# GLA mixer: gate projection moved to split reduced-width fp32 matmuls, and the state and output matmuls reordered around their PSUM banks

A Trainium2 kernel in Tile, reviewed for correctness before it was run.

## The reference

~~~python
import math
import jax, jax.numpy as jnp
from jax import lax
import numpy as np
D_MODEL = 1024
BATCH = 1
SEQ = 256
DEPTH = 2
PLE_DIM = 256
ROPE_THETA = 500000.0
NORM_EPS = 1e-6
Q_BLOCK = 128
DA_HEADS = 4
DA_DQK = 64
DA_DV = 2 * DA_DQK
DA_ROT = DA_DQK // 4
SSD_HEADS = 8
SSD_HEADDIM = 64
SSD_DINNER = SSD_HEADS * SSD_HEADDIM
SSD_GROUPS = 2
SSD_DSTATE = 128
SSD_CONV = 4
SSD_CHUNK = 128
SSD_CONV_DIM = SSD_DINNER + 2 * SSD_GROUPS * SSD_DSTATE
GLA_HEADS = 4
GLA_DK = 64
GLA_DV = 128
GLA_GATE_RANK = 16
GLA_GATE_NORMALIZER = 16.0
GLA_CHUNK = 64
DA_WIDTH = DA_HEADS * DA_DV
GLA_WIDTH = GLA_HEADS * GLA_DV
MIX_WIDTH = DA_WIDTH + SSD_DINNER + GLA_WIDTH
D_FF = -(-8 * D_MODEL // (3 * 256)) * 256
IN_SIZES = (
    DA_HEADS * 2 * DA_DQK,
    DA_HEADS * 2 * DA_DQK,
    DA_WIDTH,
    SSD_DINNER,
    SSD_CONV_DIM,
    SSD_HEADS,
    GLA_HEADS * GLA_DK,
    GLA_HEADS * GLA_DK,
    GLA_WIDTH,
    GLA_WIDTH,
    GLA_GATE_RANK,
)
IN_COLS = sum(IN_SIZES)
IN_SPLITS = tuple(int(v) for v in np.cumsum(IN_SIZES)[:-1])
kernel_name = 'hymba_style_diffattn_ssd_gla_trunk'
def rms_norm(x, gain):
    xf = x.astype(jnp.float32)
    y = xf * lax.rsqrt(jnp.mean(xf * xf, axis=-1, keepdims=True) + NORM_EPS)
    return (y * gain.astype(jnp.float32)).astype(x.dtype)
def rope_tables(positions):
    inv_freq = ROPE_THETA ** (-jnp.arange(0, DA_ROT, 2, dtype=jnp.float32) / DA_ROT)
    ang = positions.astype(jnp.float32)[..., None] * inv_freq
    return jnp.cos(ang), jnp.sin(ang)
def partial_rope(x, cos, sin):
    half = DA_ROT // 2
    x1 = x[..., :half].astype(jnp.float32)
    x2 = x[..., half:DA_ROT].astype(jnp.float32)
    c = cos[:, :, None, :]
    s = sin[:, :, None, :]
    r1 = (x1 * c - x2 * s).astype(x.dtype)
    r2 = (x2 * c + x1 * s).astype(x.dtype)
    return jnp.concatenate([r1, r2, x[..., DA_ROT:]], axis=-1)
def diff_attention(q, k, v, positions, g_q, g_k, lq1, lk1, lq2, lk2, g_sub, lambda_init):
    B, S = q.shape[:2]
    q = rms_norm(q.reshape(B, S, DA_HEADS * 2, DA_DQK), g_q)
    k = rms_norm(k.reshape(B, S, DA_HEADS * 2, DA_DQK), g_k)
    v = v.reshape(B, S, DA_HEADS, DA_DV)
    cos, sin = rope_tables(positions)
    q = partial_rope(q, cos, sin).reshape(B, S, DA_HEADS, 2, DA_DQK)
    k = partial_rope(k, cos, sin).reshape(B, S, DA_HEADS, 2, DA_DQK)
    lam = (jnp.exp(jnp.sum(lq1.astype(jnp.float32) * lk1.astype(jnp.float32)))
           - jnp.exp(jnp.sum(lq2.astype(jnp.float32) * lk2.astype(jnp.float32)))
           + lambda_init)
    scale = DA_DQK ** -0.5
    n_blk = S // Q_BLOCK
    qb = q.reshape(B, n_blk, Q_BLOCK, DA_HEADS, 2, DA_DQK).transpose(1, 0, 2, 3, 4, 5)
    key_idx = jnp.arange(S)
    def one_block(args):
        qi, bi = args
        s = jnp.einsum('bqhcd,bkhcd->bhcqk', qi, k,
                       preferred_element_type=jnp.float32) * scale
        q_idx = bi * Q_BLOCK + jnp.arange(Q_BLOCK)
        causal = key_idx[None, :] <= q_idx[:, None]
        s = jnp.where(causal, s, -jnp.inf)
        pr = jax.nn.softmax(s, axis=-1)
        attn = pr[:, :, 0] - lam * pr[:, :, 1]
        return jnp.einsum('bhqk,bkhd->bqhd', attn.astype(v.dtype), v)
    out = lax.map(one_block, (qb, jnp.arange(n_blk)))
    out = out.transpose(1, 0, 2, 3, 4).reshape(B, S, DA_HEADS, DA_DV)
    out = rms_norm(out, g_sub) * (1.0 - lambda_init)
    return out.reshape(B, S, DA_WIDTH)
def ssd_mixer(z, xbc, dt_raw, conv_w, conv_b, dt_bias, a_log, d_skip, g_norm):
    B, S = z.shape[:2]
    G, R, P, N, L = SSD_GROUPS, SSD_HEADS // SSD_GROUPS, SSD_HEADDIM, SSD_DSTATE, SSD_CHUNK
    nc = S // L
    xbc = lax.conv_general_dilated(
        xbc, conv_w[:, None, :], window_strides=(1,), padding=[(SSD_CONV - 1, 0)],
        dimension_numbers=('NWC', 'WIO', 'NWC'), feature_group_count=SSD_CONV_DIM) + conv_b
    xbc = jax.nn.silu(xbc)
    xs, bs, cs = jnp.split(xbc, [SSD_DINNER, SSD_DINNER + G * N], axis=-1)
    dt = jax.nn.softplus(dt_raw.astype(jnp.float32) + dt_bias.astype(jnp.float32))
    a = -jnp.exp(a_log.astype(jnp.float32))
    xh = xs.astype(jnp.float32).reshape(B, nc, L, G, R, P)
    xdt = xh * dt.reshape(B, nc, L, G, R)[..., None]
    bm = bs.astype(jnp.float32).reshape(B, nc, L, G, N)
    cm = cs.astype(jnp.float32).reshape(B, nc, L, G, N)
    cum = jnp.cumsum((dt * a).reshape(B, nc, L, G, R), axis=2)
    seg = cum[:, :, :, None] - cum[:, :, None, :]
    causal = jnp.tril(jnp.ones((L, L), dtype=bool))[:, :, None, None]
    decay = jnp.exp(jnp.where(causal, seg, -jnp.inf))
    cb = jnp.einsum('bclgn,bcsgn->bclsg', cm, bm)
    y_diag = jnp.einsum('bclsgr,bcsgrp->bclgrp', cb[..., None] * decay, xdt)
    decay_to_end = jnp.exp(cum[:, :, -1:] - cum)
    states = jnp.einsum('bclgn,bclgrp->bcgrpn', bm, xdt * decay_to_end[..., None])
    chunk_decay = jnp.exp(cum[:, :, -1])
    def step(h, inp):
        st, dec = inp
        return dec[..., None, None] * h + st, h
    h0 = jnp.zeros((B, G, R, P, N), jnp.float32)
    _, prev = lax.scan(step, h0, (states.transpose(1, 0, 2, 3, 4, 5),
                                  chunk_decay.transpose(1, 0, 2, 3)))
    prev = prev.transpose(1, 0, 2, 3, 4, 5)
    y_off = jnp.einsum('bclgn,bcgrpn->bclgrp', cm, prev) * jnp.exp(cum)[..., None]
    y = y_diag + y_off + d_skip.astype(jnp.float32).reshape(G, R)[:, :, None] * xh
    y = y.reshape(B, S, SSD_DINNER) * jax.nn.silu(z.astype(jnp.float32))
    y = rms_norm(y.reshape(B, S, G, SSD_DINNER // G), g_norm.reshape(G, SSD_DINNER // G))
    return y.reshape(B, S, SSD_DINNER).astype(z.dtype)
def gla_mixer(q, k, v, g_out, gate_lr, w_gate2, b_gate, g_norm):
    B, S = q.shape[:2]
    H, DK, DV, L = GLA_HEADS, GLA_DK, GLA_DV, GLA_CHUNK
    nc = S // L
    gk = jax.nn.log_sigmoid((gate_lr @ w_gate2 + b_gate).astype(jnp.float32)) / GLA_GATE_NORMALIZER
    qf = q.astype(jnp.float32).reshape(B, nc, L, H, DK) * (DK ** -0.5)
    kf = k.astype(jnp.float32).reshape(B, nc, L, H, DK)
    vf = v.astype(jnp.float32).reshape(B, nc, L, H, DV)
    bcum = jnp.cumsum(gk.reshape(B, nc, L, H, DK), axis=2)
    q_dec = qf * jnp.exp(bcum)
    k_inv = kf * jnp.exp(-bcum)
    att = jnp.einsum('bclhd,bcshd->bchls', q_dec, k_inv)
    att = jnp.where(jnp.tril(jnp.ones((L, L), dtype=bool)), att, 0.0)
    o_intra = jnp.einsum('bchls,bcshv->bclhv', att, vf)
    k_end = kf * jnp.exp(bcum[:, :, -1:] - bcum)
    states = jnp.einsum('bclhd,bclhv->bchdv', k_end, vf)
    chunk_decay = jnp.exp(bcum[:, :, -1])
    def step(st_prev, inp):
        st, dec = inp
        return dec[..., None] * st_prev + st, st_prev
    s0 = jnp.zeros((B, H, DK, DV), jnp.float32)
    _, prev = lax.scan(step, s0, (states.transpose(1, 0, 2, 3, 4),
                                  chunk_decay.transpose(1, 0, 2, 3)))
    prev = prev.transpose(1, 0, 2, 3, 4)
    o_inter = jnp.einsum('bclhd,bchdv->bclhv', q_dec, prev)
    o = (o_intra + o_inter).reshape(B, S, H, DV)
    o = rms_norm(o, g_norm) * jax.nn.silu(g_out.astype(jnp.float32).reshape(B, S, H, DV))
    return o.reshape(B, S, GLA_WIDTH).astype(q.dtype)
def setup_inputs(seed: int = 0) -> dict:
    key = jax.random.key(seed)
    ks = iter(jax.random.split(key, 48))
    def nrm(shape, scale):
        return jax.random.normal(next(ks), shape, jnp.float32) * scale
    def gain(shape):
        return 1.0 + nrm(shape, 0.02)
    x = nrm((BATCH, SEQ, D_MODEL), 1.0)
    p = nrm((DEPTH, BATCH, SEQ, PLE_DIM), 1.0)
    positions = jnp.broadcast_to(jnp.arange(SEQ, dtype=jnp.int32)[None, :], (BATCH, SEQ))
    dt0 = jnp.exp(jax.random.uniform(next(ks), (DEPTH, SSD_HEADS), jnp.float32)
                  * (math.log(0.1) - math.log(0.001)) + math.log(0.001))
    ssd_dt_bias = dt0 + jnp.log(-jnp.expm1(-dt0))
    ssd_a_log = jnp.log(jax.random.uniform(next(ks), (DEPTH, SSD_HEADS), jnp.float32,
                                           minval=1.0, maxval=16.0))
    return {
        'x': x,
        'p': p,
        'positions': positions,
        'attn_norm': gain((DEPTH, D_MODEL)),
        'w_in': nrm((DEPTH, D_MODEL, IN_COLS), D_MODEL ** -0.5),
        'da_q_norm': gain((DEPTH, DA_DQK)),
        'da_k_norm': gain((DEPTH, DA_DQK)),
        'da_lambda_q1': nrm((DEPTH, DA_DQK), 0.1),
        'da_lambda_k1': nrm((DEPTH, DA_DQK), 0.1),
        'da_lambda_q2': nrm((DEPTH, DA_DQK), 0.1),
        'da_lambda_k2': nrm((DEPTH, DA_DQK), 0.1),
        'da_sub_norm': gain((DEPTH, DA_DV)),
        'ssd_conv_w': nrm((DEPTH, SSD_CONV, SSD_CONV_DIM), SSD_CONV ** -0.5),
        'ssd_conv_b': nrm((DEPTH, SSD_CONV_DIM), 0.02),
        'ssd_dt_bias': ssd_dt_bias,
        'ssd_a_log': ssd_a_log,
        'ssd_d': 1.0 + nrm((DEPTH, SSD_HEADS), 0.1),
        'ssd_norm': gain((DEPTH, SSD_DINNER)),
        'gla_w_gate2': nrm((DEPTH, GLA_GATE_RANK, GLA_HEADS * GLA_DK), GLA_GATE_RANK ** -0.5),
        'gla_b_gate': nrm((DEPTH, GLA_HEADS * GLA_DK), 0.02),
        'gla_norm': gain((DEPTH, GLA_DV)),
        'w_out': nrm((DEPTH, MIX_WIDTH, D_MODEL), MIX_WIDTH ** -0.5),
        'ffn_norm': gain((DEPTH, D_MODEL)),
        'w_ffn_gate': nrm((DEPTH, D_MODEL, D_FF), D_MODEL ** -0.5),
        'w_ffn_up': nrm((DEPTH, D_MODEL, D_FF), D_MODEL ** -0.5),
        'w_ffn_down': nrm((DEPTH, D_FF, D_MODEL), D_FF ** -0.5),
        'ple_w_proj': nrm((DEPTH, PLE_DIM, D_MODEL), PLE_DIM ** -0.5),
        'ple_w_gate': nrm((DEPTH, D_MODEL, D_MODEL), D_MODEL ** -0.5),
    }
def reference(x, p, positions, attn_norm, w_in, da_q_norm, da_k_norm, da_lambda_q1,
              da_lambda_k1, da_lambda_q2, da_lambda_k2, da_sub_norm, ssd_conv_w, ssd_conv_b,
              ssd_dt_bias, ssd_a_log, ssd_d, ssd_norm, gla_w_gate2, gla_b_gate, gla_norm,
              w_out, ffn_norm, w_ffn_gate, w_ffn_up, w_ffn_down, ple_w_proj, ple_w_gate):
    h = x
    for i in range(DEPTH):
        lambda_init = 0.8 - 0.6 * math.exp(-0.3 * i)
        a = rms_norm(h, attn_norm[i])
        proj = a @ w_in[i]
        (da_q, da_k, da_v, ssd_z, ssd_xbc, ssd_dt,
         gla_q, gla_k, gla_v, gla_g, gla_lr) = jnp.split(proj, IN_SPLITS, axis=-1)
        y_da = diff_attention(da_q, da_k, da_v, positions, da_q_norm[i], da_k_norm[i],
                              da_lambda_q1[i], da_lambda_k1[i], da_lambda_q2[i],
                              da_lambda_k2[i], da_sub_norm[i], lambda_init)
        y_ssd = ssd_mixer(ssd_z, ssd_xbc, ssd_dt, ssd_conv_w[i], ssd_conv_b[i],
                          ssd_dt_bias[i], ssd_a_log[i], ssd_d[i], ssd_norm[i])
        y_gla = gla_mixer(gla_q, gla_k, gla_v, gla_g, gla_lr, gla_w_gate2[i],
                          gla_b_gate[i], gla_norm[i])
        mix = jnp.concatenate([y_da, y_ssd.astype(y_da.dtype), y_gla.astype(y_da.dtype)], axis=-1)
        h = h + mix @ w_out[i]
        f = rms_norm(h, ffn_norm[i])
        h = h + (jax.nn.silu(f @ w_ffn_gate[i]) * (f @ w_ffn_up[i])) @ w_ffn_down[i]
        h = h + jax.nn.sigmoid(h @ ple_w_gate[i]) * (p[i] @ ple_w_proj[i])
    return h
_drawn_inputs = setup_inputs
def setup_inputs(seed=0):
    import zlib
    import numpy as np
    out = dict(_drawn_inputs(seed))
    spreads = {}
    factors = {'da_q_norm': 5.929,
     'da_k_norm': 5.775,
     'da_lambda_q1': 4.195,
     'da_lambda_q2': 2.698,
     'da_lambda_k2': 3.752,
     'da_sub_norm': 5.942,
     'ssd_conv_b': 2.999,
     'ssd_norm': 4.362,
     'gla_b_gate': 8.0,
     'gla_norm': 7.486,
     'ffn_norm': 3.389}
    for name, (base, spread) in spreads.items():
        noise = np.random.default_rng([zlib.crc32(name.encode()), seed]).standard_normal(out[name].shape)
        drawn = base * np.exp(spread * noise) if base else spread * noise
        out[name] = __import__('jax').numpy.asarray(drawn.astype(out[name].dtype))
    for name, factor in factors.items():
        out[name] = (out[name] * factor).astype(out[name].dtype)
    return out
~~~

## The kernel before

This version passed the check below.

Parts that the change does not touch are left out, as marked.

~~~python
import math
from contextlib import ExitStack
import numpy as np
import concourse.bass as bass
import concourse.tile as tile
from concourse import mybir
from concourse._compat import with_exitstack
F32 = mybir.dt.float32
F32R = mybir.dt.float32r
BF16 = mybir.dt.bfloat16
I32 = mybir.dt.int32
U32 = mybir.dt.uint32
AF = mybir.ActivationFunctionType
ALU = mybir.AluOpType
AX = mybir.AxisListType
PSUM = bass.MemoryType.PSUM
P = 128
D = 1024
T = 256
DEPTH = 2
EPS = 1e-6
KD = D // P
FF = 2816
NFF = FF // P
SLOT = 512
NSLOT = 49
NHALF = 6
NSTAGE = 3
AHEAD = 2
BEFORE = False
NACC = 5
WSLOT = 2176
WARM = 18
HOLD = 2
CUTS = {2: 4, 3: 2}
PINNED = 2
O_ATTN = 0
O_FFN = O_ATTN + 8
O_CW = O_FFN + 8
O_CB = O_CW + 32
O_SSDN = O_CB + 8
O_GLAN = O_SSDN + 4
O_SUB = O_GLAN + 1
O_DTB = O_SUB + 1
O_ALOG = O_DTB + 8
O_DSK = O_ALOG + 8
O_QKG = O_DSK + 8
NPAR = O_QKG + 128
C_ID = 0
C_U = 128
C_G = 256
C_TRI = 384
C_MASK = 512
C_NEG = 640
C_FREQ = 768
C_OFF = 800
C_PH = 832
NCST = 864
PLAN = [
# ... lines 60 to 79 left out
PLAN_OUT = [('gla', 'da'), ('da',), (), ('da', 'da')]
# ... lines 81 to 90 left out
def trunk_kernel(ctx: ExitStack, tc: tile.TileContext, a: dict):
    nc = tc.nc
    pe, dve, act, pool = nc.tensor, nc.vector, nc.scalar, nc.gpsimd
    cp = ctx.enter_context(tc.tile_pool(name="const", bufs=1))
    wp = ctx.enter_context(tc.tile_pool(name="weights", bufs=3))
    sp = ctx.enter_context(tc.tile_pool(name="slots", bufs=NSLOT))
    tp = ctx.enter_context(tc.tile_pool(name="small", bufs=2))
    ps = ctx.enter_context(tc.tile_pool(name="psum", bufs=1, space=PSUM))
# ... lines 99 to 101 left out
        return f"{s}_{n_names[0]}"
    def slot(s, dt=F32):
        return sp.tile([P, SLOT], dt, tag="slot", name=nm(s))
    def small(s, shape, dt=F32):
        return tp.tile(shape, dt, tag=s, name=nm(s))
    def bank_acc():
        return ps.tile([P, 512], F32, tag="acc", bufs=NACC, name=nm("acc"))
    def bank():
        return ps.tile([P, 512], F32, tag="mix", bufs=8 - NACC, name=nm("pm"))
    def v3(ap, n):
        return ap.rearrange("p (a b) -> p a b", a=n)
    par = [cp.tile([P, NPAR], F32, name=f"par{i}") for i in range(DEPTH)]
    cst = cp.tile([P, NCST], F32, name="cst")
    pos = cp.tile([P, 2, a["pos"].shape[-1]], I32, name="pos")
    h = cp.tile([P, KD, T], F32, name="h")
    act.dma_start(par[0][:, 0:O_CW], a["par"][0][:, 0:O_CW])
    ident = cst[:, C_ID:C_ID + P]
    upper = cst[:, C_U:C_U + P]
    after = cst[:, C_G:C_G + P]
    tri = cst[:, C_TRI:C_TRI + P]
    gmask = cst[:, C_MASK:C_MASK + P].bitcast(U32)
    ones = cp.tile([P, 1], F32, name="ones")
    pool.memset(ones, 1.0)
    act.activation(small("first", [P, 1]), ones, AF.Copy)
    lrx = [cp.tile([P, P], F32, name=f"lrx{b}") for b in range(2)]
    for b in range(2):
        pool.memset(lrx[b], 0.0)
        pool.memset(lrx[b][:, 16:17], 1.0)
    attm = [cp.tile([P, 4, P], F32, name=f"attm{e}") for e in range(2)]
    for e in range(2):
        (pool if e else dve).memset(attm[e], 0.0)
    warm = attm[0][:, 0].bitcast(BF16)
    wb = bank()
    for n in range(WARM):
        pe.matmul(wb[:, :2 * P], warm[:, :P], warm, start=True, stop=True)
    def soon():
        return tc.high_priority(offset=100)
    def rsqrt(out, x, shape, scale, eps):
        v = small("rs_v", shape)
        t = small("rs_t", shape)
        dve.tensor_scalar(v, x, scale, eps, op0=ALU.mult, op1=ALU.add)
        rsqrt_of(out, v, t)
    def rsqrt_of(out, v, t):
        dve.tensor_scalar(out.bitcast(I32), v.bitcast(I32), 1, None, op0=ALU.logical_shift_right)
        dve.tensor_scalar(out.bitcast(I32), out.bitcast(I32), -1.0, float(0x5F3759DF),
                          op0=ALU.mult, op1=ALU.add)
        for _ in range(3):
            dve.tensor_tensor(t, out, out, ALU.mult)
            dve.scalar_tensor_tensor(t, t, -0.5, v, ALU.mult, ALU.mult)
            dve.scalar_tensor_tensor(out, t, 1.5, out, ALU.add, ALU.mult)
    def load_w(src, k_n, width, cuts=1, before=None):
        st = wp.tile([P, WSLOT], F32, tag="stage", bufs=NSTAGE, name=nm("st"))
        halves = [(0, (k_n + 1) // 2), ((k_n + 1) // 2, k_n)]
        parts = []
        for k0, k1 in halves:
            wh = wp.tile([P, WSLOT // 2], F32R, tag="whi", bufs=NHALF, name=nm("wh"))
            wl = wp.tile([P, WSLOT // 2], F32R, tag="wlo", bufs=NHALF, name=nm("wl"))
            n = (k1 - k0) * width
            for c in range(max(1, cuts // 2)):
                if before is not None:
                    before(k0 + c)
                s = slice(c * n // (cuts // 2), (c + 1) * n // (cuts // 2)) if cuts > 1 else slice(0, n)
                o = slice(k0 * width + s.start, k0 * width + s.stop)
                if cuts > 1:
                    nc.sync.dma_start(st[:, o], src[:, o])
                elif k0 == 0:
                    nc.sync.dma_start(st[:, :k_n * width], src)
                i_hi = act.activation(wh[:, s], st[:, o], AF.Copy)
                i_lo = dve.tensor_tensor(wl[:, s], st[:, o], wh[:, s].bitcast(F32), ALU.subtract)
            for k in range(k1 - k0):
                parts.append((wh[:, k * width:(k + 1) * width], wl[:, k * width:(k + 1) * width]))
# ... lines 173 to 175 left out
    def product(out, pairs):
        n = len(pairs)
        for i, (sh, sl, mh, ml) in enumerate(pairs):
            pe.matmul(out, sh, mh, start=i == 0, stop=False)
            pe.matmul(out, sh, ml, start=False, stop=False)
            pe.matmul(out, sl, mh, start=False, stop=i == n - 1)
    def product_t(out, w, lo, x, ks, n, wide):
        for k, (wh, wl) in zip(ks, w, strict=True):
            sh, sl, hi = wh[:, lo:lo + P], wl[:, lo:lo + P], x[k][:, :T]
            if wide:
                pe.matmul(out, sh, x[k], start=k == 0, stop=False)
            else:
                pe.matmul(out, sh, hi, start=k == 0, stop=False)
                pe.matmul(out, sh, x[k][:, T:], start=False, stop=False)
            pe.matmul(out[:, :T], sl, hi, start=False, stop=k == n - 1)
    def gemm_t(blocks, x, wide=False, split=0, apart=False):
        n = len(x)
        apart = apart or split or wide
# ... lines 194 to 200 left out
    def pairs_x(w, b, x):
        s = slice(b * P, (b + 1) * P)
        return [(xk[:, s], xk[:, T:][:, s]) + wk for wk, xk in zip(w, x, strict=True)]
    def operand(x, c, gains):
        xc = slot("x", F32R)
        hi, lo = xc[:, :T], xc[:, T:]
        if gains is None:
            act.activation(hi, h[:, c], AF.Copy)
            dve.tensor_tensor(lo, h[:, c], hi.bitcast(F32), ALU.subtract)
        else:
            g = gains[:, c:c + 1]
            act.activation(hi, h[:, c], AF.Copy, scale=g)
            dve.scalar_tensor_tensor(lo, h[:, c], g, hi.bitcast(F32), ALU.mult, ALU.subtract)
        x.append(xc)
    def both(out, pb):
        act.activation(out, pb[:, T:], AF.Copy)
        dve.tensor_tensor(out, pb[:, :T], out, ALU.add)
    def square(c2, acc):
        sq = slot("ssq") if acc is None else slot("sq")
        act.activation(sq, h[:, 2 * c2:2 * c2 + 2].rearrange("p a b -> p (a b)"), AF.Square)
        if acc is None:
            return sq
        pool.tensor_tensor(acc, acc, sq, ALU.add)
        return acc
    def token_norm(acc):
        dve.tensor_tensor(acc[:, :T], acc[:, :T], acc[:, T:], ALU.add)
        pb = bank()
        for b in range(2):
            pe.matmul(pb[:, b:b + 1], acc[:, b * P:(b + 1) * P], ones, start=True, stop=True)
        rcol = small("rcol", [P, 2])
        with soon():
            rsqrt(rcol, pb[:, 0:2], [P, 2], 1.0 / D, EPS)
        return rcol
    def token_rows(rcol):
        rbc = small("rbc", [P, T])
        pb = bank()
        for b in range(2):
            pe.matmul(pb[:, b * P:(b + 1) * P], rcol[:, b:b + 1].to_broadcast([P, P]), ident,
                      start=True, stop=True)
        act.activation(rbc, pb[:, :T], AF.Copy)
        return rbc.unsqueeze(1).to_broadcast([P, 2, T])
    def headed(ap, n, w=64):
        return ap.unsqueeze(2).to_broadcast([P, n, w])
    posf = cp.tile([P, 2], F32, name="posf")
    ang = cp.tile([P, 2, 32], F32, name="ang")
    kk = cp.tile([P, 2, 32], F32, name="kk")
    rope = cp.tile([P, 2, 32], F32, name="rope")
    negb = cp.tile([P, P], BF16, name="negb")
    idb = cp.tile([P, P], BF16, name="idb")
    after_r = cp.tile([P, P], F32R, name="after_r")
    lam = cp.tile([P, DEPTH], F32, name="lam")
    gsub = cp.tile([P, DEPTH], F32, name="gsub")
    expa = cp.tile([P, DEPTH, 8], F32, name="expa")
    def setup():
        dve.tensor_copy(posf, pos[:, :, 0])
        for b in range(2):
            dve.tensor_scalar(ang[:, b], cst[:, C_FREQ:C_FREQ + 32], posf[:, b:b + 1], None, op0=ALU.mult)
            dve.scalar_tensor_tensor(kk[:, b], ang[:, b], 1.0 / (2.0 * math.pi),
                                     cst[:, C_OFF:C_OFF + 32], ALU.mult, ALU.add)
        dve.tensor_scalar(kk, kk, 12582912.0, 12582912.0, op0=ALU.add, op1=ALU.subtract)
        for part in _two_pi_parts():
            dve.scalar_tensor_tensor(ang, kk, -part, ang, ALU.mult, ALU.add)
        dve.tensor_tensor(ang, ang, cst[:, C_PH:C_PH + 32].unsqueeze(1).to_broadcast([P, 2, 32]), ALU.add)
        lim = float(np.float32(3.1415925))
        dve.tensor_scalar(ang, ang, lim, -lim, op0=ALU.min, op1=ALU.max)
        act.activation(rope, ang, AF.Sin)
    def setup_scalars():
        act.activation(idb, ident, AF.Copy)
        act.activation(after_r, after, AF.Copy)
        act.activation(negb, cst[:, C_NEG:C_NEG + P], AF.Copy)
        for i in range(DEPTH):
            li = 0.8 - 0.6 * math.exp(-0.3 * i)
            lt = slot("lam")
            pool.dma_start(lt[:, :256], a["lam"][i])
            lv = lt[:, :256].rearrange("p (a b c) -> p a b c", a=2, b=2)
            pr = small("lampr", [P, 2, 64])
            dve.tensor_tensor(pr, lv[:, :, 0], lv[:, :, 1], ALU.mult)
            sm = small("lamsm", [P, 2])
            dve.tensor_reduce(sm, pr, AX.X, ALU.add)
            act.activation(sm, sm, AF.Exp)
            dve.scalar_tensor_tensor(lam[:, i:i + 1], sm[:, 1:2], -li, sm[:, 0:1], ALU.add, ALU.subtract)
            dve.tensor_scalar(gsub[:, i:i + 1], par[i][:, O_SUB:O_SUB + 1], 1.0 - li, None, op0=ALU.mult)
            act.activation(expa[:, i], par[i][:, O_ALOG:O_ALOG + 8], AF.Exp)
    def da_evac(i, t, pbs, S):
        sq, g = slot("dsq"), slot("qg")
        o = O_QKG + 64 * (t // 2)
        for b in range(2):
            s, src = slice(b * T, (b + 1) * T), pbs[b][:, (t % 2) * T:(t % 2 + 1) * T]
            act.activation(sq[:, s], src, AF.Square)
            dve.tensor_reduce(S["ss"][:, b, 4 * t:4 * t + 4], v3(sq[:, s], 4), AX.X, ALU.add)
# ... lines 291 to 424 left out
    def ssd_dt(i, dtr):
        n = [P, 2, 8]
        e, t, s, p, dt, dta = (small(k, n) for k in ("sde", "sdt", "sds", "sdp", "sddt", "sdta"))
        dve.scalar_tensor_tensor(e, dtr, -1.0, dtr, ALU.mult, ALU.min)
        act.activation(e, e, AF.Exp)
# ... lines 430 to 438 left out
        dve.scalar_tensor_tensor(dt, p, 2.0, dt, ALU.mult, ALU.add)
        dve.scalar_tensor_tensor(dta, dt, -1.0, expa[:, i].unsqueeze(1).to_broadcast(n), ALU.mult, ALU.mult)
        return dt, dta
    def ssd_conv(i, t, pb, rbc):
        pr = par[i]
        xv = small("xp", [P, 2, T + 3])
        pool.memset(xv[:, :, 0:3], 0.0)
        dve.tensor_tensor(xv[:, :, 3:], v3(pb, 2), rbc, ALU.mult)
        o = slot("conv")
# ... lines 448 to 458 left out
    def ssd_gen(i, S):
# ... lines 460 to 464 left out
        def token_major(b):
            pb = bank()
            for blk in range(4):
                s = (blk % 2) * T + b * P
# ... lines 469 to 474 left out
        def decays(b):
            ms = []
            for g in range(2):
                pd = bank()
                for n, r in enumerate(rs[b][g]):
                    pe.matmul(pd, after_r, r, start=n == 0, stop=n == 1)
# ... lines 481 to 483 left out
                dve.tensor_tensor(v3(m, 4), v3(m, 4),
                                  cbm[:, o:o + P].unsqueeze(1).to_broadcast([P, 4, P]), ALU.mult)
                ms.append(m)
            return ms
        def masked_dta(b):
            out = []
            hi, lo = small("dtah", [P, 8], F32R), small("dtal", [P, 8])
            dve.tensor_copy(hi, dta[:, b])
            dve.tensor_tensor(lo, dta[:, b], hi.bitcast(F32), ALU.subtract)
            for g in range(2):
                out.append([])
                for d in (hi.bitcast(F32), lo):
                    r = slot("r", F32R)
                    dve.tensor_tensor(v3(r, 4), upper.unsqueeze(1).to_broadcast([P, 4, P]),
                                      headed(d[:, 4 * g:4 * g + 4], 4, P), ALU.mult)
                    out[-1].append(r)
            return out
        def rows(b, ms):
            py = bank()
            for hd in range(8):
                pe.matmul(py[:, hd * 64:(hd + 1) * 64], ms[hd // 4][:, (hd % 4) * P:(hd % 4 + 1) * P],
                          xdt[b][:, hd * 64:(hd + 1) * 64], start=True, stop=True)
            y = xd[b]
            dve.tensor_tensor(y, py, y, ALU.add)
            dve.tensor_tensor(y, y, sz[b], ALU.mult)
            sq = slot("ysq")
            ss = small("yss", [P, 2])
            for g in range(2):
                act.activation(sq[:, g * T:(g + 1) * T], y[:, g * T:(g + 1) * T], AF.Square,
                               accum_out=ss[:, g:g + 1])
            f = small("yf", [P, 2])
            rsqrt(f, ss, [P, 2], 1.0 / 256, EPS)
            for g in range(2):
                dve.tensor_scalar(y[:, g * T:(g + 1) * T], y[:, g * T:(g + 1) * T], f[:, g:g + 1], None,
                                  op0=ALU.mult)
        def out(b):
            pt = bank()
            for blk in range(4):
                pe.transpose(pt[:, blk * P:(blk + 1) * P], xd[b][:, blk * P:(blk + 1) * P], ident)
            mx = mixed(S, 1) if b == 0 else S["mix"][1]
            for blk in range(4):
                parts(mx[blk], b * P, pt[:, blk * P:(blk + 1) * P],
                      pr[:, O_SSDN + blk:O_SSDN + blk + 1])
        pc = bank()
        pe.matmul(pc[:, 0:8], after, dta[:, 0], start=True, stop=True)
        pe.matmul(pc[:, 8:16], upper, dta[:, 1], start=True, stop=True)
        ce = small("ce", [P, 16])
        act.activation(ce, pc[:, 0:16], AF.Exp)
        token_major(0)
        rs = [masked_dta(0)]
        yield
        pcb = bank()
        for b in range(2):
            for g in range(2):
                s = g * T + b * P
                o = (2 * b + g) * P
                pe.matmul(pcb[:, o:o + P], bt[:, s:s + P], ct[:, s:s + P], start=True, stop=True)
        cbm = slot("cbm")
        dve.tensor_tensor(v3(cbm, 4), v3(pcb, 4), upper.unsqueeze(1).to_broadcast([P, 4, P]), ALU.mult)
        token_major(1)
        yield
        pbx = bank()
        for g in range(2):
            pe.transpose(pbx[:, g * P:(g + 1) * P], bt[:, g * T:g * T + P], ident)
        bx = slot("bx")
        act.activation(bx[:, :T], pbx[:, :T], AF.Copy)
        xe = slot("xe")
        dve.tensor_tensor(v3(xe, 8), v3(xdt[0], 8), headed(ce[:, 0:8], 8), ALU.mult)
        m0 = decays(0)
        yield
        pst = bank()
        for g in range(2):
            pe.matmul(pst[:, g * T:(g + 1) * T], bx[:, g * P:(g + 1) * P], xe[:, g * T:(g + 1) * T],
                      start=True, stop=True)
        st = slot("st")
        act.activation(st, pst, AF.Copy)
        rows(0, m0)
        rs.append(masked_dta(1))
        yield
        po = bank()
        for g in range(2):
            pe.matmul(po[:, g * T:(g + 1) * T], ct[:, g * T + P:g * T + 2 * P], st[:, g * T:(g + 1) * T],
                      start=True, stop=True)
        ot = slot("ot")
        dve.tensor_tensor(v3(ot, 8), v3(po, 8), headed(ce[:, 8:16], 8), ALU.mult)
        dve.tensor_tensor(xd[1], xd[1], ot, ALU.add)
        m1 = decays(1)
        yield
        rows(1, m1)
        yield
        out(0)
        yield
        out(1)
        yield
    def gla_gates_gen(i, S):
        wt = slot("w2")
        pool.dma_start(wt[:, :256], a["w2"][i])
        pl = bank()
        for b in range(2):
            pe.transpose(pl[:, b * P:(b + 1) * P], lrx[b], ident)
        lrt = slot("lrt")
        act.activation(lrt[:, :T], pl[:, :T], AF.Copy)
        yield
        pg = bank()
        for b in range(2):
            pe.matmul(pg[:, b * T:(b + 1) * T], lrt[:, b * P:(b + 1) * P], wt[:, :256], start=True, stop=True)
        e = slot("ge")
        act.activation(e, pg, AF.Abs)
        act.activation(e, e, AF.Exp, scale=-1.0)
        act.activation(e, e, AF.Ln, bias=1.0)
        gk = slot("gk")
        dve.scalar_tensor_tensor(gk, pg, 0.0, e, ALU.min, ALU.subtract)
        yield
        pb = bank()
        for j in range(2):
            for b in range(2):
                pe.matmul(pb[:, j * T + b * P:j * T + (b + 1) * P], gk[:, b * T + j * P:b * T + (j + 1) * P],
                          tri, start=True, stop=True)
        ex, ei = slot("ex"), slot("ei")
        act.activation(ex, pb, AF.Exp)
        act.activation(ei, pb, AF.Exp, scale=-1.0)
        S["ex"], S["ei"] = ex, ei
        yield
    def gla_gen(i, S):
        q, k, ex, ei = S["gq"], S["gk"], S["ex"], S["ei"]
        dve.tensor_tensor(q, q, ex, ALU.mult)
        dve.tensor_tensor(k, k, ei, ALU.mult)
        yield
        pa = [bank(), bank()]
        for j in range(2):
            for b in range(2):
                o = (2 * j + b) * P
                s = slice(j * T + b * P, j * T + (b + 1) * P)
                for e in range(2):
                    r = slice(64 * e, 64 * e + 64)
                    pe.matmul(pa[e][:, o:o + P], k[r, s], q[r, s], start=True, stop=True)
        for e in range(2):
            dve.copy_predicated(attm[e], gmask.unsqueeze(1).to_broadcast([P, 4, P]), v3(pa[e], 4))
        pt = bank()
        for j in range(2):
            for b in range(2):
                pe.transpose(pt[:, (2 * b + j) * P:(2 * b + j + 1) * P],
                             k[:, j * T + b * P:j * T + (b + 1) * P], ident)
        kx = slot("kx")
        act.activation(kx, pt, AF.Copy)
        yield
        v = S["gv"]
        pst = []
        for c in range(3):
            b, r = c // 2, slice(64 * (c % 2), 64 * (c % 2) + 64)
            pb = bank()
            for j in range(2):
                pe.matmul(pb[:, j * T:(j + 1) * T], kx[r, (2 * b + j) * P:(2 * b + j + 1) * P],
                          v[b][r, j * T:(j + 1) * T], start=True, stop=True)
            pst.append(pb)
        prev = [None]
        for c in range(3):
            st = slot("gst")
            pv = pst[c].rearrange("p (j e d) -> p j e d", j=2, e=2)
            sv = v3(st[:, :T], 2)
            for e in range(2):
                r = slice(64 * e, 64 * e + 64)
                if c:
                    dve.tensor_tensor(sv[r], pv[r, :, e], v3(prev[c][:, :T], 2)[r], ALU.add)
                else:
                    dve.tensor_copy(sv[r], pv[r, :, e])
            for j in range(2):
                col = j * T + c * 64 + 63
                dve.tensor_scalar(sv[:, j], sv[:, j], ex[:, col:col + 1], None, op0=ALU.mult)
            prev.append(st)
        yield
        po = [bank(), bank()]
        for j in range(2):
            for b in range(2):
                o = (2 * j + b) * P
                for e in range(2):
                    hd = 2 * j + e
                    r = slice(64 * e, 64 * e + 64)
                    pe.matmul(po[e][:, o:o + P], attm[e][:, 2 * j + b], v[b][:, hd * P:(hd + 1) * P],
                              start=True, stop=True)
                    for cc in range(2):
                        c = 2 * b + cc
                        if c:
                            s = j * T + b * P + cc * 64
                            pe.matmul(po[e][64 * cc:64 * cc + 64, o:o + P], q[r, s:s + 64],
                                      prev[c][r, j * P:(j + 1) * P], start=False, stop=True,
                                      skip_group_check=True)
        ys, sg = [], S["sg"]
        for e in range(2):
            yn = head_norm(po[e])
            for b in range(2):
                y = yn.rearrange("p (j b d) -> p j b d", j=2, b=2)[:, :, b]
                g = sg[b].rearrange("p (j e d) -> p j e d", j=2, e=2)[:, :, e]
                dve.tensor_tensor(y, y, g, ALU.mult)
            ys.append(yn)
        yield
        gcol = par[i][:, O_GLAN:O_GLAN + 1]
        mx = mixed(S, 2)
        for e in range(2):
            pt = bank()
            for n in range(4):
                pe.transpose(pt[:, n * P:(n + 1) * P], ys[e][:, n * P:(n + 1) * P], ident)
            for j in range(2):
                parts(mx[2 * j + e], 0, pt[:, j * T:(j + 1) * T], gcol)
        yield
    units = []
    def step(S, *names):
        for n in names:
            if n not in S["gens"]:
                S["gens"][n] = {"da": da_gen, "ssd": ssd_gen, "gates": gla_gates_gen, "gla": gla_gen}[n](S["i"], S)
            next(S["gens"][n], None)
    def in_units(i, S, x):
        pr = par[i]
        made = {}
        def xunits(name, t, evac):
            def go(half):
                def f(w):
# ... lines 701 to 703 left out
                    for k in range(4):
                        wh, wl = w[k]
                        kk_ = 4 * half + k
                        for b in range(2):
                            xh, xl = x[kk_][:, b * P:(b + 1) * P], x[kk_][:, T + b * P:T + (b + 1) * P]
                            pe.matmul(pb[b], xh, wh, start=kk_ == 0, stop=False)
                            pe.matmul(pb[b], xh, wl, start=False, stop=False)
                            pe.matmul(pb[b], xl, wh, start=False, stop=kk_ == KD - 1)
                    if half:
                        evac(pb)
# ... lines 714 to 718 left out
        def q_evac(pb):
            S["ss"], S["qg"] = small("dss", [P, 2, 16]), []
            for t in range(2):
                da_evac(i, t, pb, S)
            S["rcol"] = token_norm(S["acc"])
            S["acc"] = None
            if i == 0:
                setup_scalars()
        def k_evac(pb):
            for t in range(2):
                da_evac(i, 2 + t, pb, S)
            if i == 0:
                setup()
        def val_evac(key, func=AF.Copy):
            def f(pb):
                S[key] = [slot(key), slot(key)]
                for b in range(2):
                    act.activation(S[key][b], pb[b], func, scale=S["rcol"][:, b:b + 1])
            return f
        def zunit(half):
            def go(w):
                if half == 0:
                    S["sz"] = [slot("sz"), slot("sz")]
                    S["dtr"] = small("dtr", [P, 2, 8])
                rcol = S["rcol"]
                for b in range(2):
                    pb = bank_acc()
                    product(pb[:, :272], pairs_x(w, b, x))
                    act.activation(S["sz"][b][:, half * T:(half + 1) * T], pb[:, :T], AF.Silu,
                                   scale=rcol[:, b:b + 1])
                    if half == 0:
                        dve.scalar_tensor_tensor(S["dtr"][:, b], pb[:, T:T + 8], rcol[:, b:b + 1],
                                                 pr[:, O_DTB:O_DTB + 8], ALU.mult, ALU.add)
                    else:
                        dve.tensor_scalar(lrx[b][:, 0:16], pb[:, T:T + 16], rcol[:, b:b + 1], None,
                                          op0=ALU.mult)
                if half == 1:
                    S["dt"], S["dta"] = ssd_dt(i, S["dtr"])
            made[f"z{half}"] = (a["w_z"][i, half], KD, 272, go)
        def conv_evac(t):
            def f(pb):
                if "rbc" not in S:
                    S["rbc"] = token_rows(S["rcol"])
                S["xbc"].append(ssd_conv(i, t, pb, S["rbc"]))
            return f
        def gq_evac(pb):
            S["gq"] = slot("gq")
            dve.scalar_tensor_tensor(v3(S["gq"], 2), v3(pb, 2), 0.125, S["rbc"], ALU.mult, ALU.mult)
        def gk_evac(pb):
            S["gk"] = slot("gkk")
            dve.tensor_tensor(v3(S["gk"], 2), v3(pb, 2), S["rbc"], ALU.mult)
        def ple_go(w):
            for c2 in range(4):
                pb = bank_acc()
                for c in range(2):
                    o = (2 * c2 + c) * P
                    product(pb[:, c * T:(c + 1) * T],
                            [(wh[:, o:o + P], wl[:, o:o + P]) + pk for (wh, wl), pk in zip(w, S["px"], strict=True)])
                o = slot("ple")
                act.activation(o, pb, AF.Copy)
                S["ple"].append(o)
        xunits("q", 0, q_evac)
        xunits("k", 1, k_evac)
# ... lines 782 to 794 left out
    def p_operand(i):
        pt = slot("pin")
        nc.sync.dma_start(pt, a["p"][i])
        ph, pl = slot("ph", F32R), slot("pl", F32R)
        act.activation(ph, pt, AF.Copy)
        dve.tensor_tensor(pl, pt, ph.bitcast(F32), ALU.subtract)
        return [(ph[:, k * T:(k + 1) * T], pl[:, k * T:(k + 1) * T]) for k in range(2)]
    def out_units(i, S, x):
# ... lines 803 to 810 left out
        def second(c4):
            def go(w):
                for c2 in (2 * c4, 2 * c4 + 1):
                    for pb, lo, hi in gemm_t(lambda c: (w, (2 * (c2 % 2) + c) * P), S["mix"][0],
                                             apart=c2 == 3):
                        hv = h[:, 2 * c2 + lo:2 * c2 + hi]
                        dve.tensor_tensor(hv, v3(pb, hi - lo), hv, ALU.add)
                        for c in range(2 * c2 + lo, 2 * c2 + hi):
                            operand(x, c, par[i][:, O_FFN:O_FFN + 8])
                    S["acc"] = square(c2, S["acc"])
# ... lines 821 to 825 left out
    def ffn_units(i, S, x, xg):
# ... lines 827 to 832 left out
        def gated(gu):
# ... lines 834 to 836 left out
            ac = slot("act", F32R)
            act.activation(ac[:, :T], gu[:, :T], AF.Copy)
            dve.tensor_tensor(ac[:, T:], gu[:, :T], ac[:, :T].bitcast(F32), ALU.subtract)
            ax.append(ac)
        held = []
        def up(j):
            def go(w):
                held.append(summed(gemm_t(lambda c: (w[c * KD:(c + 1) * KD], 0), x, True,
                                          6 if j == 0 else 0)))
                if j == 0:
                    S["rcol"] = token_norm(S["acc"])
                if j == HOLD:
                    S["rbc"] = token_rows(S["rcol"])
                if j >= HOLD:
                    for gu in held:
# ... lines 852 to 854 left out
        def down(n):
            def go(w):
                c, half = n // 2, n % 2
                if half == 0:
                    S["pd"] = bank_acc()
                product_t(S["pd"], w, 0, ax, range(11 * half, 11 * half + 11), NFF, True)
                if half:
                    d = slot("down")[:, :T]
# ... lines 863 to 871 left out
    def gate_units(i, S, xg, nxt):
        def gate(c2):
            def go(w):
                pieces = gemm_t(lambda c: (w, c * P), xg, split=6 if c2 == 0 else 0, apart=c2 == 3)
                g = slot("gate")
                for pb, lo, hi in pieces:
                    s = slice(lo * T, hi * T)
                    gv, hv = v3(g[:, s], hi - lo), h[:, 2 * c2 + lo:2 * c2 + hi]
                    act.activation(g[:, s], pb, AF.Sigmoid)
                    dve.tensor_tensor(g[:, s], g[:, s], S["ple"][c2][:, s], ALU.mult)
                    dve.tensor_tensor(hv, hv, gv, ALU.add)
                    if nxt is not None:
                        for c in range(2 * c2 + lo, 2 * c2 + hi):
                            operand(nxt[1], c, par[i + 1][:, O_ATTN:O_ATTN + 8])
                    else:
                        nc.sync.dma_start(a["out"][:, 2 * c2 + lo:2 * c2 + hi], hv)
                if nxt is not None:
                    nxt[0]["acc"] = square(c2, nxt[0]["acc"])
# ... lines 890 to 894 left out
    for i in range(DEPTH):
        S = state[i]
# ... lines 897 to 935 left out
def _constants():
# ... lines 937 to 943 left out
    c[:, C_MASK:C_MASK + P] = same & (r[:, None] <= r[None, :])
    c[:, C_NEG:C_NEG + P] = np.where(r[:, None] < r[None, :], -3e38, 0.0)
    freq = np.float32(500000.0) ** (-np.arange(0, 16, 2, dtype=np.float32) / np.float32(16))
    c[:, C_FREQ:C_FREQ + 32] = np.tile(freq, 4)
    turns = np.repeat([0.25, 0.25, 0.5, 0.0], 8)
    c[:, C_OFF:C_OFF + 32] = turns
    c[:, C_PH:C_PH + 32] = turns * 2.0 * np.pi
    return c
def _layout(w):
    f = np.float32
    z = {k: np.asarray(v) for k, v in w.items()}
    def cols(v, n):
        return v.reshape(DEPTH, n, P).transpose(0, 2, 1)
    def rows(v):
        return np.broadcast_to(v[:, None, :], (DEPTH, P, v.shape[-1]))
    def ktiles(m, width):
        l, k, n = m.shape
        return (m.reshape(l, k // P, P, n // width, width).transpose(0, 3, 2, 1, 4)
                .reshape(l, n // width, P, -1))
    out = {}
    x = z["x"]
    out["x"] = x[0].T.reshape(KD, P, T).transpose(1, 0, 2)
    out["p"] = z["p"][:, 0].transpose(0, 2, 1).reshape(DEPTH, 2, P, T).transpose(0, 2, 1, 3).reshape(DEPTH, P, 512)
    pos = np.ascontiguousarray(z["positions"][0])
    out["pos"] = pos.view(np.int32).reshape(2, P, -1).transpose(1, 0, 2)
    cw = z["ssd_conv_w"].reshape(DEPTH, 4, 8, P).transpose(0, 3, 2, 1).reshape(DEPTH, P, 32)
    w2 = np.zeros((DEPTH, P, 256), f)
    w2[:, 0:16] = z["gla_w_gate2"]
    w2[:, 16] = z["gla_b_gate"]
    out["par"] = np.concatenate([
        cols(z["attn_norm"], 8), cols(z["ffn_norm"], 8), cw, cols(z["ssd_conv_b"], 8),
        cols(z["ssd_norm"], 4), cols(z["gla_norm"], 1), cols(z["da_sub_norm"], 1),
        rows(z["ssd_dt_bias"]), rows(z["ssd_a_log"]), rows(z["ssd_d"]),
        rows(z["da_q_norm"]), rows(z["da_k_norm"])], axis=2)
    out["lam"] = np.concatenate([rows(z["da_lambda_" + n]) for n in ("q1", "k1", "q2", "k2")], axis=2)
    out["w2"] = w2
    out["cst"] = _constants()
    wi = z["w_in"]
    o = np.cumsum([0, 512, 512, 512, 512, 1024, 8, 256, 256, 512, 512, 16])
    q, k, v, zz, xbc, dt, gq, gk, gv, gg, lr = (wi[:, :, o[n]:o[n + 1]] for n in range(11))
    out["w_x"] = (np.concatenate([q, k, v, gv, gg], axis=2).reshape(DEPTH, 2, 4, P, 5, 512)
                  .transpose(0, 4, 1, 3, 2, 5).reshape(DEPTH, 10, P, -1))
    out["w_t"] = ktiles(np.concatenate([xbc, gq, gk], axis=2), 256)
    pad = np.zeros((DEPTH, D, 8), f)
    out["w_z"] = ktiles(np.concatenate([zz[:, :, :256], dt, pad, zz[:, :, 256:], lr], axis=2), 272)
    wo = z["w_out"]
    out["w_o1"] = ktiles(wo[:, 512:], 256)
    out["w_o2"] = ktiles(wo[:, :512], 512)
    fg, fu = ktiles(z["w_ffn_gate"], P), ktiles(z["w_ffn_up"], P)
    out["w_f"] = np.concatenate([fg, fu], axis=3)
    wd = z["w_ffn_down"].reshape(DEPTH, 2, 11, P, 8, P).transpose(0, 4, 1, 3, 2, 5)
    out["w_d"] = wd.reshape(DEPTH, 16, P, 1408)
    out["w_g"] = ktiles(z["ple_w_gate"], 256)
    out["w_p"] = ktiles(z["ple_w_proj"], D)[:, 0]
    return {n: np.ascontiguousarray(m) for n, m in out.items()}
def kernel(**inputs):
    import concourse.bacc as _bacc
    from concourse.bass_utils import run_bass_kernel_spmd as _run
    nc = _bacc.Bacc("TRN2", target_bir_lowering=False, num_devices=1)
    arrays, args = {}, {}
    for name, arr in _layout(inputs).items():
        arrays[f"in_{name}"] = arr
        args[name] = nc.dram_tensor(f"in_{name}", arr.shape, mybir.dt.from_np(arr.dtype),
                                    kind="ExternalInput").ap()
    args["out"] = nc.dram_tensor("out_h", (P, KD, T), F32, kind="ExternalOutput").ap()
# ... lines 1009 to 1014 left out
~~~

## The change

The gate projection of the GLA mixer leaves the plain fp32 matmul for a single F32R matmul. The low-rank input and its weights are split into a rounded part and a remainder, and three products (hi·hi, hi·lo, lo·hi) are stacked along unused contraction rows, so one pass keeps near-fp32 accuracy. The chunk-state matmuls are interleaved over three banks so that most neighbours use different row halves of the array. The output matmuls issue all intra-chunk products first under one bank-opening start per bank, then accumulate the inter-chunk products alternately into the two banks.

~~~diff
--- before.py
+++ after.py
@@ -125,9 +125,10 @@
     act.activation(small("first", [P, 1]), ones, AF.Copy)
     lrx = [cp.tile([P, P], F32, name=f"lrx{b}") for b in range(2)]
     for b in range(2):
         pool.memset(lrx[b], 0.0)
-        pool.memset(lrx[b][:, 16:17], 1.0)
+        for o in (16, 48):
+            pool.memset(lrx[b][:, o:o + 1], 1.0)
     attm = [cp.tile([P, 4, P], F32, name=f"attm{e}") for e in range(2)]
     for e in range(2):
         (pool if e else dve).memset(attm[e], 0.0)
     warm = attm[0][:, 0].bitcast(BF16)
@@ -575,19 +576,21 @@
         yield
         out(1)
         yield
     def gla_gates_gen(i, S):
-        wt = slot("w2")
+        wt, wr = slot("w2"), slot("w2r", F32R)
         pool.dma_start(wt[:, :256], a["w2"][i])
+        act.activation(wr[:, :256], wt[:, :256], AF.Copy)
+        dve.tensor_tensor(wr[32:64, :256], wt[32:64, :256], wr[32:64, :256].bitcast(F32), ALU.subtract)
         pl = bank()
         for b in range(2):
             pe.transpose(pl[:, b * P:(b + 1) * P], lrx[b], ident)
-        lrt = slot("lrt")
+        lrt = slot("lrt", F32R)
         act.activation(lrt[:, :T], pl[:, :T], AF.Copy)
         yield
         pg = bank()
         for b in range(2):
-            pe.matmul(pg[:, b * T:(b + 1) * T], lrt[:, b * P:(b + 1) * P], wt[:, :256], start=True, stop=True)
+            pe.matmul(pg[:, b * T:(b + 1) * T], lrt[:, b * P:(b + 1) * P], wr[:, :256], start=True, stop=True)
         e = slot("ge")
         act.activation(e, pg, AF.Abs)
         act.activation(e, e, AF.Exp, scale=-1.0)
         act.activation(e, e, AF.Ln, bias=1.0)
@@ -627,16 +630,14 @@
         kx = slot("kx")
         act.activation(kx, pt, AF.Copy)
         yield
         v = S["gv"]
-        pst = []
-        for c in range(3):
-            b, r = c // 2, slice(64 * (c % 2), 64 * (c % 2) + 64)
-            pb = bank()
-            for j in range(2):
-                pe.matmul(pb[:, j * T:(j + 1) * T], kx[r, (2 * b + j) * P:(2 * b + j + 1) * P],
+        pst = [bank() for _ in range(3)]
+        for j in range(2):
+            for c in (0, 1, 2):
+                b, r = c // 2, slice(64 * (c % 2), 64 * (c % 2) + 64)
+                pe.matmul(pst[c][:, j * T:(j + 1) * T], kx[r, (2 * b + j) * P:(2 * b + j + 1) * P],
                           v[b][r, j * T:(j + 1) * T], start=True, stop=True)
-            pst.append(pb)
         prev = [None]
         for c in range(3):
             st = slot("gst")
             pv = pst[c].rearrange("p (j e d) -> p j e d", j=2, e=2)
@@ -657,18 +658,19 @@
             for b in range(2):
                 o = (2 * j + b) * P
                 for e in range(2):
                     hd = 2 * j + e
+                    pe.matmul(po[e][:, o:o + P], attm[e][:, 2 * j + b], v[b][:, hd * P:(hd + 1) * P],
+                              start=o == 0, stop=False, skip_group_check=True)
+        for j in range(2):
+            for c in range(1, 4):
+                b, cc = c // 2, c % 2
+                o, s = (2 * j + b) * P, j * T + c * 64
+                for e in range(2):
                     r = slice(64 * e, 64 * e + 64)
-                    pe.matmul(po[e][:, o:o + P], attm[e][:, 2 * j + b], v[b][:, hd * P:(hd + 1) * P],
-                              start=True, stop=True)
-                    for cc in range(2):
-                        c = 2 * b + cc
-                        if c:
-                            s = j * T + b * P + cc * 64
-                            pe.matmul(po[e][64 * cc:64 * cc + 64, o:o + P], q[r, s:s + 64],
-                                      prev[c][r, j * P:(j + 1) * P], start=False, stop=True,
-                                      skip_group_check=True)
+                    pe.matmul(po[e][64 * cc:64 * cc + 64, o:o + P], q[r, s:s + 64],
+                              prev[c][r, j * P:(j + 1) * P], start=False, stop=True,
+                              skip_group_check=True)
         ys, sg = [], S["sg"]
         for e in range(2):
             yn = head_norm(po[e])
             for b in range(2):
@@ -749,10 +751,13 @@
                     if half == 0:
                         dve.scalar_tensor_tensor(S["dtr"][:, b], pb[:, T:T + 8], rcol[:, b:b + 1],
                                                  pr[:, O_DTB:O_DTB + 8], ALU.mult, ALU.add)
                     else:
-                        dve.tensor_scalar(lrx[b][:, 0:16], pb[:, T:T + 16], rcol[:, b:b + 1], None,
-                                          op0=ALU.mult)
+                        lr, hi = small("lr", [P, 16]), lrx[b][:, 0:64].rearrange("p (a c) -> p a c", a=2)
+                        dve.tensor_scalar(lr, pb[:, T:T + 16], rcol[:, b:b + 1], None, op0=ALU.mult)
+                        dve.tensor_copy(hi[:, :, 0:16].bitcast(F32R),
+                                        lr.unsqueeze(1).to_broadcast([P, 2, 16]))
+                        dve.tensor_tensor(lrx[b][:, 64:80], lr, lrx[b][:, 0:16], ALU.subtract)
                 if half == 1:
                     S["dt"], S["dta"] = ssd_dt(i, S["dtr"])
             made[f"z{half}"] = (a["w_z"][i, half], KD, 272, go)
         def conv_evac(t):
@@ -967,10 +972,11 @@
     pos = np.ascontiguousarray(z["positions"][0])
     out["pos"] = pos.view(np.int32).reshape(2, P, -1).transpose(1, 0, 2)
     cw = z["ssd_conv_w"].reshape(DEPTH, 4, 8, P).transpose(0, 3, 2, 1).reshape(DEPTH, P, 32)
     w2 = np.zeros((DEPTH, P, 256), f)
-    w2[:, 0:16] = z["gla_w_gate2"]
-    w2[:, 16] = z["gla_b_gate"]
+    for r in (0, 32, 64):
+        w2[:, r:r + 16] = z["gla_w_gate2"]
+        w2[:, r + 16] = z["gla_b_gate"]
     out["par"] = np.concatenate([
         cols(z["attn_norm"], 8), cols(z["ffn_norm"], 8), cw, cols(z["ssd_conv_b"], 8),
         cols(z["ssd_norm"], 4), cols(z["gla_norm"], 1), cols(z["da_sub_norm"], 1),
         rows(z["ssd_dt_bias"]), rows(z["ssd_a_log"]), rows(z["ssd_d"]),
~~~

## The check

The check is the build for the chip, then a run in the instruction-level simulator with its race detector on. The run must end, and the outputs must be finite and agree with the reference within bounds. The ways it can end:

A. it passes
B. a data race: two accesses to the same memory (SBUF, PSUM or DRAM) that nothing orders, a PSUM bank conflict among them
C. a semaphore race: a wait that different increments can meet, or an increment or clear that is not ordered with a wait and can change what the wait sees
D. deadlock or hang: instructions wait on each other for ever, whether the build finds the cycle, the simulator stops, or the run times out
E. NaN or inf turns up in an output or on the way
F. wrong values: finite, but they differ from the reference by more than the check allows
G. a read of memory that was never written or still holds another tile's data, or an access out of bounds
H. the build refuses the kernel: no space, an operand or instruction that the hardware rules do not allow, or a check of the builder such as low-precision accumulation
I. the chip stops the program with an error

## The review, before the run

**Output banks `po[0]`, `po[1]`: the riskiest place.** Only the matmul with `start=o == 0` opens each bank. The loops run j, b, e, so the first matmul on each `po[e]` has o = 0. It writes 128 partitions and so covers all four quadrants. The Trainium skill's PSUM page says such a start clears the written-bits of the whole 2 KiB bank, not only of the addressed columns. The matmuls at o = 128, 256 and 384 with `start=False` therefore overwrite on first touch. The second loop adds to the same columns.

This fails if another matmul on the same bank runs before its opening one at o = 0. All are on the tensor engine, and Tile keeps same-bank matmuls within one tensor in queue order, so program order holds.

Columns o = 0 and 256 on partitions 0–63 never see `stop=True`. Stop has no effect on the data, both kinds of matmul carry `skip_group_check=True`, and the passing `product_t` already leaves the T: half without a stop.

**Inter-chunk indices.** The old start was `j * T + b * P + cc * 64`; with c = 2b+cc the new `j * T + c * 64` is equal. `range(1, 4)` matches the old `if c`, and `prev` has four entries. Neighbouring matmuls use row halves e = 0 and 1 and go to different banks, so two row tiles do not meet in one bank.

**State banks `pst`.** Three "mix" banks exist (`8 - NACC` = 3). The old code also held three at once, because all reads follow the loop. This generator's earlier tiles there, `pa` and `pt`, are released by `copy_predicated` and the `kx` copy, both earlier in the code. Each column half has its own start, and clearing bits leaves the finished half's data alone.

**Gate contraction, row by row.**
- Rows 0–15: hi × rounded w. Row 16: 1 × rounded bias.
- Rows 32–47: hi × (w − rounded w). Row 48: 1 × bias remainder.
- Rows 64–79: lo × rounded w. Row 80: weight row holds the bias, but `lrx` column 80 stays at its memset 0, so it adds nothing.
- All other `lrx` columns and `w2` rows are zero.

The subtraction covers `wr[32:64]` only, so rows 64–80 keep the rounded weights. The bias is counted once. The dropped term is lo × lo, as in `product`.

**Uninitialised reads.** `wr[:, :256]` and `lrt[:, :T]` are written on all 128 partitions before use. The one-columns 16 and 48 lie outside `hi[:, :, 0:16]`, so layer two keeps them.

**Dtypes.** Both gate operands are F32R, written by instructions with F32R outputs. The transpose still takes F32 data and the F32 identity. Copying hi from PSUM to F32R rounds an already rounded value. The in-place subtract reads and writes the same elements, and both its SBUF inputs start at partition 32.

**Ordering.** The memsets, copy, subtract and transposes on `lrx`, the DMA to `wt`, and the ACT-then-DVE writes to `wr` are all tile accesses that Tile tracks. Reuse of `lrx` in layer two is an ordinary write-after-read.

**Slots.** `w2r` adds one tile of the 49-slot tag. At the generator's first step three of its slots are live instead of two. `wt` is free after the subtract. The plan is not shown, so a tight moment at step one cannot be fully excluded.

**SBUF.** Slots take 100,352 bytes, weights 78,336, constants about 20,400, and visible small tags about 9,400. That is about 208,500 of about 212,800. The new `lr` tag costs 128 bytes.

**APs.** `hi[:, :, 0:16].bitcast(F32R)` is a same-size bitcast of a strided view with a contiguous last dim. The broadcast copies a form used elsewhere.

Least trust: the single start per `po` bank, then slot pressure.

Chances: A 0.87, B 0.02, C 0.01, D 0.02, E 0.01, F 0.03, G 0.01, H 0.03, I 0.00.

Forecast: A.

## The result

The version passed the check. It also gave the right result on a Trainium2 chip.

## Which parts matter

Each of these was run through the same check:

- the change without its part at lines 129 to 129 (from `pool.memset(lrx[b][:, 16:17], 1.0)`) of the kernel before: passed the check
- the change without its part at lines 584 to 589 (from `lrt = slot("lrt")`) of the kernel before: gave wrong values ("output 0 (1, 256, 1024): relative error 1.999e-01 (under 2e-2 is asked for); farthest at (0, 209, 97): -28.495986938476562 for -12.360791206359863")
- the change without its part at lines 661 to 670 (from `r = slice(64 * e, 64 * e + 64)`) of the kernel before: passed the check

## Why

**Gate projection.** `_layout` puts the same weights at rows 0, 32 and 64, and the bias at rows 16, 48 and 80. `act.activation(wr[:, :256], wt[:, :256], AF.Copy)` rounds all rows. The subtract on `wr[32:64, :256]` then turns only the middle copy into the remainder w − round(w).

On the other side, `lrx` holds hi in columns 0–15 and 32–47, and lo in columns 64–79. Columns 16 and 48 hold 1, and column 80 keeps its memset 0. The sum is hi·round(w) + hi·(w − round(w)) + lo·round(w), with the bias counted once.

The run without lines 584 to 589 decides how much hangs on this. It goes back to an F32 `lrt` and multiplies by `wt[:, :256]`, whose three copies are all the full weights. The sum becomes 2·hi·w + lo·w + 2·bias, roughly twice the gate input. The check answered "output 0 (1, 256, 1024): relative error 1.999e-01 (under 2e-2 is asked for)". Plain fp32 operands cannot cost that much accuracy, so the repeated rows are the cause. That is arithmetic.

The run without line 129 leaves column 48 at 0, which drops the bias remainder. It passed. At this bound, a missing remainder of the bias does not show. Whether the other remainder terms are needed is not run.

**Output banks.** In the new order, each `po[e]` gets four intra-chunk matmuls with `start=o == 0`, and then the inter-chunk ones with `start=False`. The first of the four has o = 0 and writes all 128 partitions. The Trainium skill's page on PSUM says a start clears the written-bits of the whole 2 KiB bank in the quadrants written. So o = 128, 256 and 384 overwrite on first touch and set their own bits, and every later matmul adds.

Keeping `start=True` on each block in this order would have broken it: the start at o = 384 clears the bits of columns 0–383, and the inter-chunk matmuls there would replace the intra-chunk sums. That is not run.

The old loop could start every block, because each block received its additions before the next start. The run without lines 661 to 670, which restores that loop, passed. The two orders are equally correct for this check, and the reorder is not needed for correctness.

**Row halves.** In the second loop, e = 0 (rows 0–63) writes only `po[0]`, and e = 1 writes only `po[1]`. In the state loop, c = 0 and 2 use the lower half and c = 1 the upper, each into its own `pst[c]`. Within each of these two loops, no bank receives half-height matmuls from both 64-row halves; the intra-chunk matmuls before the second loop use all 128 rows.

**Banks and indices.** `pst` needs three "mix" banks and `8 - NACC` is 3. The old code also filled three before its first read, and this generator's earlier tiles there, `pa` and `pt`, are read earlier in the code. `j * T + c * 64` equals the old `j * T + b * P + cc * 64`, since c = 2b + cc.

**Initialised data and order.** `lrx` is zeroed whole before its ones are set, and `z1` rewrites only columns 0–15, 32–47 and 64–79, so the ones survive into the second layer. All accesses are to tiles, so the framework orders the copy, the subtract, the transposes and the matmuls.

**What is not settled.** `w2r` adds a holder of the 49-slot tag. The plan that interleaves the units is left out, so the margin in slots cannot be counted; the pass shows only that it sufficed.

## On a chip

By the Trainium skill's PSUM page, matmuls from different row tiles that write one bank and quadrant at the same time can raise an error or give silently wrong sums on silicon; whether the simulator models this is not shown. In the state loop and the inter-chunk loop, half-height matmuls from different row halves go to different banks, and the version also gave the right result on a Trainium2 chip. That one result does not cover every timing.

## The review in hindsight

The forecast of A was right. Two steps decided it. The first is the row-by-row account of the contraction, ending in "The subtraction covers `wr[32:64]` only, so rows 64–80 keep the rounded weights. The bias is counted once." The run that multiplied by `wt` instead shows this was a place where values could go wrong. The second is the reading of `start=o == 0` as one clearing of the whole bank, with the later blocks overwriting on first touch.

One statement is firmer than the code shows. The review says "The dropped term is lo × lo". The remainder in `wr[32:64]` and lo in `lrt` are themselves written as F32R, so they too may lose low bits; the width of F32R is not shown. Any such loss would be of second order, and the version passed.

The ranking put the output banks first. No run shown tested a wrong start there; the only failing run lies in the gate projection.

## What to carry to other kernels

When several products are stacked along the contraction rows of one matmul, write out each row of both operands and check that the sum counts every term once; multiplying by the unsplit weights here gave a relative error of 0.2. A lost rounding remainder may pass a 2e-2 bound, as the dropped bias remainder did, so reading must confirm those rows. When matmuls that share a PSUM bank are reordered, recheck every start flag, because a start clears the written-bits of the whole bank in its quadrants.
